# A change to a kernel

A Trainium2 kernel in raw Bass. Each change is traced through the code before it is run; then its result is given, and at the end why.

## The inputs

From the reference program:

~~~python
D_MODEL = 2048
BATCH = 1
SEQ = 512
DEPTH = 1
CHUNK = 64
N_MIXERS = 2
EPS = 1e-6
SSM_EXPAND = 2
D_INNER = SSM_EXPAND * D_MODEL
SSM_HEADDIM = 64
SSM_HEADS = D_INNER // SSM_HEADDIM
SSM_GROUPS = 8
SSM_HEADS_PER_GROUP = SSM_HEADS // SSM_GROUPS
SSM_STATE = 128
SSM_CONV = 4
SSD_CHUNK = CHUNK
CONV_DIM = D_INNER + 2 * SSM_GROUPS * SSM_STATE
SSM_IN = D_INNER + CONV_DIM + SSM_HEADS
DT_MIN = 1e-3
DT_MAX = 1e-1
POOL_EXPAND = 2
D_POOL = POOL_EXPAND * D_MODEL
POOL_WINDOWS = (2, 4, 8, 16)
POOL_GROUPS = len(POOL_WINDOWS)
POOL_GROUP_DIM = D_POOL // POOL_GROUPS
D_MIX = D_MODEL
D_RNN = D_MIX // 2
RNN_BLOCKS = 16
RNN_BLOCK = D_RNN // RNN_BLOCKS
CONV_WIDTH = 4
LRU_C = 8.0
MLA_HEADS = 8
QK_NOPE = 128
QK_ROPE = 64
V_HEAD = 128
D_ATT = MLA_HEADS * V_HEAD
Q_LORA = 512
KV_LORA = 512
ROPE_THETA = 10000.0
Q_BLOCK = 128
IN_SPLITS = (D_RNN, D_RNN, Q_LORA, KV_LORA, QK_ROPE, D_ATT)
D_IN = D_RNN + D_RNN + Q_LORA + KV_LORA + QK_ROPE + D_ATT
ADA_SCALE = 0.5
def setup_inputs(seed=0):
    out = dict(first_inputs(seed))
    for name, value in second_inputs(seed + 1).items():
        if name != "x":
            out[name + "_2"] = value
    return out
def setup_inputs(seed=0):
    import zlib
    import numpy as np
    out = dict(_drawn_inputs(seed))
    spreads = {}
    factors = {'ssm_conv_b': 5.634,
     'b_ada_2': 5.668,
     'conv_b_2': 8.0,
     'b_rg_a_2': 200.0,
     'b_rg_x_2': 64.0,
     'q_a_norm_2': 8.0,
     'w_uq_2': 3.723,
     'kv_a_norm_2': 8.0,
     'q_norm_nope_2': 8.0,
     'q_norm_rope_2': 8.0,
     'k_norm_nope_2': 8.0,
     'k_norm_rope_2': 8.0,
     'w_rg_a_2': 2.772}
    for name, (base, spread) in spreads.items():
        noise = np.random.default_rng([zlib.crc32(name.encode()), seed]).standard_normal(out[name].shape)
        drawn = base * np.exp(spread * noise) if base else spread * noise
        out[name] = __import__('jax').numpy.asarray(drawn.astype(out[name].dtype))
    for name, factor in factors.items():
        out[name] = (out[name] * factor).astype(out[name].dtype)
    return out
~~~

## The kernel

This version passes the check below. Parts that the changes do not touch are left out, as marked.

~~~python
from contextlib import ExitStack
import numpy as np
import concourse.bass as bass
from concourse import mybir
F32 = mybir.dt.float32
F32R = mybir.dt.float32r
I32 = mybir.dt.int32
ALU = mybir.AluOpType
ACT = mybir.ActivationFunctionType
AX_X = mybir.AxisListType.X
P = 128
SEQ = 512
NT = SEQ // P
D = 2048
KB = D // P
# ... lines 16 to 29 left out
UKT = 4
UCOL = 256
UNIT = UKT * UCOL
UPP = KB // UKT
PANELS = 5
GU = PANELS * UPP
KR_UNITS = KB // UKT
ADA = 3 * D
# ... lines 38 to 45 left out
RNN_BLOCKS = 8
# ... lines 47 to 56 left out
TKT, TCOL = 2, 512
# ... lines 58 to 61 left out
OUT_PANELS = D // TCOL
# ... lines 63 to 65 left out
U_RNN = U_OUT1 + OUT_PANELS * OUT1_UPP
RNN_PANELS, QKV_PANELS, GA_PANELS = 8, 4, 4
U_QKV = U_RNN + RNN_PANELS * UPP
# ... lines 69 to 72 left out
U_END = U_OUT2 + OUT_PANELS * OUT2_UPP
# ... lines 74 to 77 left out
ROUND = 1.5 * 2 ** 23
PI32 = 3.1415925
TURN = (6.28125, 2.0 ** -9 - 2.0 ** -16, 2 * np.pi - 6.28125 - 2.0 ** -9 + 2.0 ** -16)
X_BANKS = 6
X_EARLY = 5
# ... lines 83 to 89 stand in the diff
Q_BANKS, K_BANKS = (4, 2), (3, 4)
def tile_bank(g, t):
    return t % 2 if g else FIRST_BANKS[t]
def head_and_rows(k):
    return k % 2, k // 2
# ... lines 95 to 102 left out
        self.eng, self.sem, self.n, self.base = eng, sem, 0, 0
    def done(self, instruction):
        instruction.then_inc(self.sem, 1)
        self.n += 1
# ... lines 107 to 117 left out
def build_program(nc, x, ln_g, final_g, ssm_w_in, ssm_conv_w, ssm_conv_b, ssm_dt_bias, ssm_a_log, ssm_d,
# ... lines 119 to 121 left out
    ctx = ExitStack()
    with ctx:
        sem_names = {}
        def sem(name):
            assert name not in sem_names
            sem_names[name] = ctx.enter_context(nc.semaphore(name))
            return sem_names[name]
        def sb(name, shape, dt=F32, scope=ctx):
            return scope.enter_context(nc.sbuf_tensor(name, shape, dt))
        cs_rows = nc.dram_tensor("cs_rows", (HEADS, SEQ), F32).ap()
        y_rows = nc.dram_tensor("y_rows", (D_INNER, SEQ), F32).ap()
        x1_rows = nc.dram_tensor("x1_rows", (SEQ, D), F32).ap()
        ada_part = nc.dram_tensor("ada_part", (P, ADA), F32).ap()
        ps = ctx.enter_context(nc.psum_tensor("ps", [P, 8, 512], F32))
# ... lines 136 to 139 left out
        ones = sb("ones", [P, P])
# ... lines 141 to 148 left out
        scope1 = ExitStack()
# ... lines 150 to 163 left out
        scope_x = ExitStack()
        xt = sb("xt", [P, NT, D], F32, scope_x)
        xjunk = sb("xjunk", [P, D], F32, scope_x)
# ... lines 167 to 176 left out
        scope_x.close()
        scope_g = ExitStack()
# ... lines 179 to 195 left out
        gz = sb("gz", [P, GB, SEQ], F32, scope_g)
        yt = sb("yt", [P, GB, SEQ], F32, scope_g)
        scope_g.close()
        scope1.close()
# ... lines 200 to 205 stand in the diff
                   for i in range(1)]
        y_in = sb("y_in", [P, 2, 2, SEQ], F32, scope_o)
        y_parts += [[sb(f"y_{what}{i}", [P, Y_HALF, SEQ], F32R, scope_o) for what in ("hi", "lo")]
                    for i in range(1, 2)]
        x1p = sb("x1p", [P, NT, TCOL], F32, scope_o)
        scope_o.close()
        def y_block(b, low):
            return y_parts[b // Y_HALF][low][:, b % Y_HALF, :]
        scope2 = ExitStack()
        scope_r = ExitStack()
        xr = sb("xr", [P, RNN_BLOCKS, SEQ], F32, scope_r)
        scope_r.close()
        yh_hi = sb("yh_hi", [P, RNN_BLOCKS, SEQ], F32R, scope2)
        ga = sb("ga", [P, RNN_BLOCKS, SEQ], F32, scope2)
        scope_q = ExitStack()
        qkvc = sb("qkvc", [P, 2 * LORA_KB, SEQ], F32, scope_q)
        scope_q.close()
        c_lo = sb("c_lo", [P, 2 * LORA_KB, SEQ], F32R, scope2)
        scope_f = ExitStack()
        gr = sb("gr", [P, RNN_BLOCKS, SEQ], F32, scope_f)
# ... lines 226 to 231 left out
        scope_f.close()
        scope_a = ExitStack()
        c_hi = sb("c_hi", [P, 2 * LORA_KB, SEQ], F32R, scope_a)
        scope_q = ExitStack()
# ... lines 236 to 238 left out
        scope_q.close()
        yh_lo = sb("yh_lo", [P, RNN_BLOCKS, SEQ], F32R, scope_a)
        scope_q = ExitStack()
        kv_even = sb("kv_even", [P, NT, 2, NOPE + VH], F32, scope_q)
        scope_q.close()
        xo = sb("xo", [P, NT, TCOL], F32, scope_a)
        kv_odd = sb("kv_odd", [P, NT, 2, NOPE + VH], F32, scope_a)
        kv_tok = (kv_even, kv_odd)
        scope_q = ExitStack()
        pt_even = sb("pt_even", [P, NT, SEQ], F32, scope_q)
        scope_q.close()
        oo = sb("oo", [P, NT, TCOL], F32, scope_a)
# ... lines 251 to 269 left out
        scope_a.close()
        scope2.close()
        latent_sq = (gd_sq[:], gr[:, 3, :])
        def y2_block(b, low):
            if b < RNN_BLOCKS:
                return (c_hi, c_lo)[low][:, b, :]
            return (yh_hi, yh_lo)[low][:, b - RNN_BLOCKS, :]
        scope_e = ExitStack()
        x1t = sb("x1t", [P, NT, D], F32, scope_e)
# ... lines 279 to 289 stand in the diff
        ra = [ysq[:, i * P:(i + 1) * P].rearrange("p (t n) -> p t n", t=NT) for i in range(3)]
        le = [ysq[:, 3 * P + i * RNN_BLOCKS:3 * P + (i + 1) * RNN_BLOCKS] for i in range(4)]
        scope_e2.close()
        consts_made = sem("consts_made")
        rows_zeroed = sem("rows_zeroed")
# ... lines 295 to 310 left out
        unit_used = sem("unit_used")
# ... lines 312 to 359 left out
        d_bank_freed = sem("d_bank_freed")
        x1_free = sem("x1_free")
        x1_added = sem("x1_added")
        x1_squared = sem("x1_squared")
        x1g_ready = sem("x1g_ready")
        x1g_squared = sem("x1g_squared")
# ... lines 366 to 371 stand in the diff
        gateb_landed = sem("gateb_landed")
        rope_in_landed = sem("rope_in_landed")
        ada_reduced = sem("ada_reduced")
        ada_cols_ready = sem("ada_cols_ready")
        xh_ready = sem("xh_ready")
        h_turned = sem("h_turned")
# ... lines 378 to 383 left out
        f_bank_freed = sem("f_bank_freed")
# ... lines 385 to 440 left out
        def unit_ap(ring, slot, cols_=UCOL):
            return ring[:, slot, 0:UKT * cols_].rearrange("p (k n) -> p k n", k=UKT)
# ... lines 443 to 453 left out
        def _(sp):
            for t in range(NT):
                sp.dma_start(xt[:, t, :], x[0, t * P:(t + 1) * P, :]).then_inc(x_landed[t], 16)
            for h in range(2):
                at = 2 * D_INNER + h * GROUPS * P
                sp.dma_start(unit_ap(w_raw, 0)[:, :, h * P:(h + 1) * P], w_in_rows[:, 0:UKT, at:at + P]
# ... lines 460 to 470 left out
            rows(ROW_SHIFT_B, b_ada_2[0, 0:2 * D].rearrange("(b c) -> b c", c=P))
# ... lines 472 to 483 left out
            def body(g, prev, cur):
                if not cur:
                    return
                for u in range(0 if prev else 1, GU):
# ... lines 488 to 491 left out
                    src = w_in_rows[:, kq * UKT:(kq + 1) * UKT, :]
# ... lines 493 to 521 left out
            def tok_view(ring, slot, n=TCOL):
                return ring[:, slot, 0:TKT * n].rearrange("p (k n) -> p k n", k=TKT)
            w_rows = ssm_w_out[0].rearrange("(k p) n -> p k n", p=P)
            def out1_units(i, us):
                at = i * TCOL
                for u in us:
                    if i == 0 and u < RING:
                        sp.wait_ge(lo_ready, U_OUT1 + u - RING + 1)
                        for k in range(TKT):
                            sp.dma_start(tok_view(w_raw, u)[:, k, :], w_rows[:, u * TKT + k, 0:TCOL]
                                         ).then_inc(raw_landed[u], 16)
                        continue
                    load(i * OUT1_UPP + (U_OUT1 + u - RING + 1), u % RING, tok_view(w_raw, u % RING),
                         w_rows[:, u * TKT:(u + 1) * TKT, at:at + TCOL])
# ... lines 536 to 540 left out
            def load_x1(i):
                at = i * TCOL
# ... lines 543 to 545 left out
                sp.dma_start(x1p[:], x_tok[:, :, at:at + TCOL]).then_inc(x_in_landed, 16)
            def load_ada(k):
# ... lines 548 to 552 left out
                sp.dma_start(y_in[:].rearrange("p j b n -> p (j b n)"), ada_part[:, k * D:(k + 1) * D]
                             ).then_inc(ada_in_landed, 16)
# ... lines 555 to 567 left out
            sp.sem_inc(x1_free, 16)
            sp.dma_start(gateb[:], final_g.partition_broadcast(P)).then_inc(gateb_landed, 16)
            load_x1(0)
            for i in range(1, OUT_PANELS):
# ... lines 572 to 578 left out
            def load_panel(i, unit, col):
                at = col if isinstance(col, int) else sp.snap(col)
                for u in range(UPP):
                    n = unit + u - RING + 1
                    load(n if isinstance(n, int) else sp.snap(n), u % RING, unit_ap(w_raw, u % RING),
                         w2_rows[:, u * UKT:(u + 1) * UKT, bass.ds(at, UCOL)])
            load_panel(0, U_RNN, 0)
            sp.wait_ge(unit_used, U_RNN - OUT1_UPP // 2)
            sp.wait_ge(x1_free, 16 * OUT_PANELS)
# ... lines 588 to 600 stand in the diff
                load_panel(i, i * UPP + U_QKV, i * UCOL + COL_QKV)
            for u in range(KR_UNITS):
                load(U_KR + u - RING + 1, u, unit_ap(w_raw, u, ROPE),
                     w2_rows[:, u * UKT:(u + 1) * UKT, COL_KR:COL_KR + ROPE])
            with sp.Fori(0, GA_PANELS) as i:
# ... lines 606 to 608 left out
            with sp.Fori(0, PAIRS) as i:
                for u in range(4):
                    cols_, rows_ = (2 * QH, uq_rows) if u < 2 else (TCOL, ukv_rows)
# ... lines 612 to 616 left out
            def out2_units(i, us):
                fixed = isinstance(i, int)
                at = i * TCOL if fixed else sp.snap(i * TCOL)
                for u in us:
                    n = i * OUT2_UPP + (U_OUT2 + u - RING + 1)
                    load(n if fixed else sp.snap(n), u % RING, tok_view(w_raw, u % RING),
                         w_rows[:, u * TKT:(u + 1) * TKT, bass.ds(at, TCOL)])
            def out2_rest(i):
                fixed = isinstance(i, int)
                at = i * TCOL if fixed else sp.snap(i * TCOL)
                sp.wait_ge(xo_free, i if fixed else sp.snap(i))
                sp.dma_start(xo[:], x1_tok[:, :, bass.ds(at, TCOL)]).then_inc(xo_landed, 16)
                out2_units(i, range(RING, OUT2_UPP))
            out2_units(0, range(OUT2_UPP))
            sp.wait_ge(unit_used, U_OUT2 + 1)
            sp.dma_start(xo[:], x1_tok[:, :, 0:TCOL]).then_inc(xo_landed, 16)
            out2_units(1, range(RING))
            with sp.Fori(1, OUT_PANELS - 1) as i:
                out2_rest(i)
                out2_units(i + 1, range(RING))
            out2_rest(OUT_PANELS - 1)
        @block.gpsimd
        def _(pool):
# ... lines 640 to 642 left out
            st.done(nc.gpsimd.memset(ones[:], 1.0))
# ... lines 644 to 646 left out
            st.done(nc.gpsimd.affine_select(out=tri[:], in_=ones[:], compare_op=ALU.is_ge, fill=0.0,
                                            base=0, pattern=[[1, P]], channel_multiplier=-1))
            st.done(nc.gpsimd.affine_select(out=halves[:], in_=ones[0:2, :], compare_op=ALU.is_ge, fill=0.0,
# ... lines 650 to 656 left out
            pool.sem_inc(consts_made, 1)
# ... lines 658 to 668 left out
            pool.sem_inc(yt_free, 1)
            def body(g, prev, cur):
# ... lines 671 to 683 left out
                if cur:
                    pool.wait_ge(ada_used, g * KB + KB)
                    pool.dma_start(columns(ada_part, g * ADA_COLS, ADA_COLS), ada_acc[:]).then_inc(ada_stored, 16)
                if prev:
# ... lines 688 to 690 left out
                    pool.sem_inc(yt_free, 1)
            walk(pool, body)
            pool.wait_ge(h_lo_ready, KB)
            pool.wait_ge(x1_free, 16 * (OUT_PANELS + 1))
            st.done(nc.gpsimd.memset(wblk[:], 0.0))
            st.wait()
            pool.sem_inc(gates_free, 1)
            def load_gates(j):
                pool.wait_ge(gates_free, j + 1)
                for kind, w in enumerate((w_rg_a_2, w_rg_x_2)):
# ... lines 701 to 704 left out
            for k, gain in enumerate((q_norm_nope_2, k_norm_nope_2)):
# ... lines 706 to 708 left out
            with pool.Fori(0, RNN_BLOCKS) as j:
                load_gates(j)
            pool.wait_ge(unit_used, U_PAIR)
            pool.wait_ge(rnn_done, RNN_BLOCKS)
# ... lines 713 to 718 left out
            for k, (table, half) in enumerate(((0, 0), (1, 1), (1, 0), (0, 1))):
# ... lines 720 to 740 left out
        def _(act):
# ... lines 742 to 758 left out
            def hi(g, u):
# ... lines 760 to 764 left out
                if not fixed or g or u >= RING:
                    act.wait_ge(unit_used, g * GU + u - RING + 1)
                nc.scalar.activation(w_hi[:, s, :], w_raw[:, s, :], ACT.Copy).then_inc(hi_ready, 1)
# ... lines 768 to 779 left out
            def dt_hi():
                act.wait_ge(dt_landed, 16 * 4)
                nc.scalar.activation(dt_w[:, :, 0, :], dt_raw[:], ACT.Copy).then_inc(dt_w_ready, 1)
# ... lines 783 to 790 left out
            def take_raw(g, j):
                act.wait_ge(unit_used, g * GU + (j + 1) * UPP)
# ... lines 793 to 820 left out
            def z_tanh(g, j):
                act.wait_ge(conv_done, g * 3 + 2 + j)
                act.wait_ge(unit_used, g * GU + (4 + j) * UPP)
# ... lines 824 to 876 left out
            def split_hi(unit, slot, landed):
                act.wait_ge(raw_landed[slot], landed * 16)
                act.wait_ge(unit_used, unit - RING + 1)
                nc.scalar.activation(w_hi[:, slot, :], w_raw[:, slot, :], ACT.Copy).then_inc(hi_ready, 1)
# ... lines 881 to 883 left out
            def y_hi(j):
                for b in (2 * j, 2 * j + 1):
                    if b % 2 == 0:
                        act.wait_ge(y_in_landed[j % 2], 16 * (j // 2 + 1))
                    if b == 0:
                        act.wait_ge(unit_used, U_OUT1 - UPP + 1)
                    if b == 2:
                        act.wait_ge(unit_used, U_OUT1)
                    nc.scalar.activation(y_block(b, 0), y_in[:, j % 2, b % 2, :], ACT.Copy,
# ... lines 893 to 904 left out
            def x1_squares(i):
# ... lines 906 to 914 left out
                act.dma_start(x1_tok[:, :, i * TCOL:(i + 1) * TCOL], x1p[:]).then_inc(x1_free, 16)
# ... lines 916 to 920 left out
            def x1_last_squares():
                i = OUT_PANELS - 1
# ... lines 923 to 936 left out
            x1_squares(0)
            for i in range(1, OUT_PANELS):
                last = i == OUT_PANELS - 1
                for u in range(RING, OUT1_UPP + RING - 2 * last):
# ... lines 941 to 946 stand in the diff
                nc.scalar.activation(r, r, ACT.Sqrt).then_inc(root_done, 1)
            act.wait_ge(x1_rms_ready, 1)
            for t in (2, 3):
                nc.scalar.activation(xh[:, t, 0:TCOL], x1t[:, t, 0:TCOL], ACT.Copy, scale=x1rr[:, t:t + 1]
                                     ).then_inc(xh_half_ready, 1)
            act.wait_ge(ada_cols_ready, 2)
            def modulate(kb):
                act.wait_ge(h_turned, kb + 1)
                if kb >= 4:
                    act.wait_ge(h_lo_ready, kb - 3)
# ... lines 957 to 962 stand in the diff
            make_h_hi(0)
            modulate(1)
            for kb in range(1, KB):
                if kb + 1 < KB:
                    modulate(kb + 1)
                make_h_hi(kb)
                if kb in (3, 7):
                    u = (kb + 1) // UKT + 1
                    split_hi(U_RNN + u, u, landed_before(U_RNN) + 1)
            act.wait_ge(h_turned, KB)
            act.wait_ge(xh_ready, NT * OUT_PANELS - 2)
            for u in range(UPP):
                if u == UPP - 1:
                    for n in range(2):
                        if n:
                            act.wait_ge(unit_used, U_RNN + UPP)
                        else:
                            act.wait_ge(f_bank_done, 1)
                        nc.scalar.activation(xr[:, n, :], ps[:, n, :], ACT.Copy).then_inc(f_bank_freed, 1)
                split_hi(U_RNN + RING + u, u, landed_before(U_RNN) + 2)
# ... lines 983 to 989 left out
            def kr_hi(u):
                act.wait_ge(raw_landed[u], (landed_before(U_KR) + 1) * 16)
                act.wait_ge(unit_used, U_KR + u - RING + 1)
                nc.scalar.activation(unit_ap(w_hi, u, 2 * ROPE)[:, :, 0:ROPE], unit_ap(w_raw, u, ROPE), ACT.Copy
                                     ).then_inc(hi_ready, 1)
            def make_c_hi(b):
                at = b + ROW_QA
                nc.scalar.activation(c_hi[:, bass.ds(b, 1), :].rearrange("p o n -> p (o n)"),
                                     qkvc[:, bass.ds(b, 1), :].rearrange("p o n -> p (o n)"), ACT.Copy,
                                     scale=cols[:, bass.ds(at, 1)]).then_inc(c_hi_ready, 1)
            def panels(part, unit, count, dst, lru=None, first=0):
                with act.Fori(first, count) as i:
                    for u in range(UPP):
                        if part == 3 and not first and u == 1:
                            act.wait_ge(latent_added, 2)
                            make_c_hi(i)
                        if u == UPP - 1:
                            act.wait_ge(f_bank_done, i + (part * 4 + 1))
                            nc.scalar.activation(dst[:, bass.ds(i * 2, 1), :], ps[:, 0:1, :], ACT.Copy
                                                 ).then_inc(f_bank_freed, 1)
                            act.wait_ge(unit_used, i * UPP + (unit + UPP))
                            nc.scalar.activation(dst[:, bass.ds(i * 2 + 1, 1), :], ps[:, 1:2, :], ACT.Copy
                                                 ).then_inc(f_bank_freed, 1)
                            if lru is not None:
                                act.wait_ge(var_ready, i + (lru + 1))
                                nc.scalar.activation(lt[4][:], lt[4][:], ACT.Sqrt).then_inc(dev_ready, 1)
                        if part == 2 and first:
# ... lines 1017 to 1019 left out
                        if part == 3 and first and u == 0:
                            act.wait_ge(rnn_done, RNN_BLOCKS - 1)
                            for b in range(LORA_KB - 1, 2 * LORA_KB - 1):
                                make_c_hi(b)
                        if lru is None:
# ... lines 1025 to 1037 left out
            panels(0, U_RNN, 4, xr, first=1)
            panels(1, U_RNN + 16, 4, gr)
            panels(2, U_QKV, 3, qkvc, 0)
            panels(2, U_QKV, 4, qkvc, 0, first=3)
            for u in range(RING):
                split_hi(U_GA + u, u, landed_before(U_GA) + 1)
                if u in (0, 2):
                    part = u // 2
                    if part:
                        act.wait_ge(latent_added, part)
                    else:
                        act.wait_ge(rnn_done, NT)
                        act.wait_ge(f_bank_freed, 2 * (RNN_PANELS + QKV_PANELS + 1))
                    nc.scalar.activation(gr[:, 0:LORA_KB, :], qkvc[:, part * LORA_KB:(part + 1) * LORA_KB, :], ACT.Square
# ... lines 1052 to 1056 left out
            act.wait_ge(rnn_done, RNN_BLOCKS)
# ... lines 1058 to 1060 left out
            def read_tile(g, t):
# ... lines 1062 to 1064 left out
                else:
                    act.wait_ge(unit_used, U_PAIR + g * 4 + t // 4 * 2 + 2)
                if t < 4:
# ... lines 1068 to 1071 left out
                    nc.scalar.activation(q_tok[:, t, :, :].rearrange("p h n -> p (h n)"), acc, ACT.Copy,
# ... lines 1073 to 1075 left out
                else:
                    r = rskv[:, t - 4:t - 3]
                    nc.scalar.activation(kv_tok[g % 2][:, t - 4, :, :].rearrange("p h n -> p (h n)"),
                                         ps[:, bank, :], ACT.Copy, scale=r)
# ... lines 1080 to 1083 left out
            def make_y2_hi(b):
                src = xr[:, b, :] if b < RNN_BLOCKS else ga[:, b - RNN_BLOCKS, :]
                if b >= RNN_BLOCKS:
                    act.wait_ge(head_read, b - RNN_BLOCKS + 1)
                    act.wait_ge(y2_lo_ready, b - RNN_BLOCKS + 1)
                nc.scalar.activation(y2_block(b, 0), src, ACT.Copy).then_inc(y2_hi_ready, 1)
            def turned(g):
# ... lines 1091 to 1110 left out
                nc.scalar.activation(qpt[:], ps[:, qpe_bank(g), :], ACT.Copy).then_inc(qk_ready, 1)
# ... lines 1112 to 1155 left out
            nc.scalar.activation(mask_r[:], maskn[:], ACT.Copy).then_inc(mask_ready, 1)
# ... lines 1157 to 1166 left out
            def out2_panel(i, last, first=0):
# ... lines 1168 to 1171 left out
                if last:
                    for t in range(NT):
                        act.wait_ge(o_ready, i + t + 1)
                        act.dma_start(out_tok[:, t, i * TCOL:(i + 1) * TCOL], oo[:, t, :]).then_inc(out_stored, 16)
                    return
                act.wait_ge(o_ready, i + 1)
                act.dma_start(out_tok[:, :, bass.ds(i * TCOL, TCOL)], oo[:]).then_inc(out_stored, 16)
# ... lines 1179 to 1182 left out
            act.wait_ge(out_stored, 16 * (OUT_PANELS + NT))
        @block.vector
        def _(dve):
# ... lines 1186 to 1219 left out
            def lo(g, u):
                s = u % RING
                dve.wait_ge(hi_ready, g * GU + u + 1)
                nc.vector.tensor_tensor(w_lo[:, s, :], w_raw[:, s, :], w_hi[:, s, :].bitcast(F32),
                                        ALU.subtract).then_inc(lo_ready, 1)
# ... lines 1225 to 1392 left out
            def body(g, prev, cur):
# ... lines 1394 to 1397 left out
                for u in range(GU):
# ... lines 1399 to 1414 left out
                    if prev and u == 0:
                        if not cur:
                            dve.wait_ge(z_acc_freed, 2 * GROUPS - 1)
                            dve.sem_inc(d_bank_freed, NT)
# ... lines 1419 to 1450 left out
            def split_lo(unit, slot):
                dve.wait_ge(hi_ready, unit + 1)
                nc.vector.tensor_tensor(w_lo[:, slot, :], w_raw[:, slot, :], w_hi[:, slot, :].bitcast(F32),
                                        ALU.subtract).then_inc(lo_ready, 1)
            def out1_lo(i, u):
                split_lo(i * OUT1_UPP + (U_OUT1 + u), u % RING)
            def y_lo(j):
                for b in (2 * j, 2 * j + 1):
                    dve.wait_ge(y_hi_ready, b + 1)
                    nc.vector.scalar_tensor_tensor(y_block(b, 1), y_in[:, j % 2, b % 2, :],
                                                   cols[:, ROW_NORM + b:ROW_NORM + b + 1],
                                                   y_block(b, 0).bitcast(F32), ALU.mult, ALU.subtract
# ... lines 1463 to 1482 left out
            def x1_panel(i):
                dve.wait_ge(x_in_landed, i * 16 + 16)
                for t in range(NT):
                    if t < NT - 1:
                        dve.wait_ge(d_bank_done, i * (NT - 1) + t + 1)
                    else:
                        dve.wait_ge(unit_used, i * OUT1_UPP + (U_OUT1 + OUT1_UPP))
# ... lines 1490 to 1492 left out
                    dve.sem_inc(d_bank_freed, 1)
                    if i == OUT_PANELS - 1:
                        if t == 0:
                            dve.wait_ge(unit_used, U_RNN - OUT1_UPP // 2)
                        nc.vector.tensor_tensor(xh[:, t, LAST_X1:], x1p[:, t, :], gateb[:, LAST_X1:], ALU.mult
                                                ).then_inc(x1g_ready, 1)
            def x1_gain(i):
                if i == 0:
                    dve.wait_ge(gateb_landed, 16)
                for t in range(NT):
                    dve.wait_ge(x1_squared, i * NT + (t + 1))
                    nc.vector.tensor_tensor(x1p[:, t, :], x1p[:, t, :], gateb[:, i * TCOL:(i + 1) * TCOL], ALU.mult
                                            ).then_inc(x1g_ready, 1)
            def x1_sum(i):
                dve.wait_ge(x1g_squared, i * NT + NT)
                for k, s_ in enumerate((x1ss, x1gs)):
                    part = x1_part[:, k, :]
                    if i == 0:
                        ins = nc.vector.tensor_copy(s_, part)
                    else:
                        ins = nc.vector.tensor_tensor(s_, s_, part, ALU.add)
# ... lines 1514 to 1520 left out
            def ada_cols(k):
                dve.wait_ge(ada_reduced, k + 1)
                col = (shc, scc)[k]
                at = (ROW_SHIFT_B, ROW_SCALE_B)[k]
                nc.vector.scalar_tensor_tensor(col, ps[:, 7, k * KB:(k + 1) * KB], float(k), cols[:, at:at + KB], ALU.add, ALU.add
                                               ).then_inc(ada_cols_ready, 1)
            for i in range(1, OUT_PANELS):
                dve.wait_ge(x1_summed, i)
                for u in range(RING, OUT1_UPP + RING):
# ... lines 1530 to 1535 stand in the diff
                    out1_lo(i, u)
# ... lines 1537 to 1543 stand in the diff
            st.done(nc.vector.tensor_scalar(x1rr, x1ss, EPS / D, EPS * EPS, ALU.mult, ALU.add))
            st.done(mean_eps(x1rs, x1ss, D))
            dve.wait_ge(x1g_squared, NT * OUT_PANELS)
# ... lines 1547 to 1556 stand in the diff
                if c == OUT_PANELS - 1 and t == 0:
                    dve.wait_ge(x1_free, 16 * (OUT_PANELS + 1))
                src = x1t[:, t, at] if c < OUT_PANELS - 1 else xh[:, t, at]
# ... lines 1560 to 1568 stand in the diff
                if kb < KB - 8:
                    scale_x1(kb // 4 + 2, kb % 4)
                dve.wait_ge(h_hi_ready, kb + 1)
                nc.vector.tensor_tensor(h_lo[:, kb, :], h_mod[:, kb % 4, :], h_hi[:, kb, :].bitcast(F32),
                                        ALU.subtract).then_inc(h_lo_ready, 1)
                if kb in (UKT, 2 * UKT):
# ... lines 1575 to 1585 stand in the diff
                st.done(nc.vector.tensor_copy(lconst[:, k, :], cols[:, ROW_CONV2_W + 8 * k:ROW_CONV2_W + 8 * k + 8]))
            st.done(nc.vector.tensor_copy(lconst[:, 4, :], cols[:, ROW_CONV2_B:ROW_CONV2_B + 8]))
            for k, at in ((5, ROW_RG_A), (6, ROW_RG_X)):
                st.done(nc.vector.tensor_scalar(lconst[:, k, :], cols[:, at:at + 8], 0.5, None, ALU.mult))
            lam = cols[:, ROW_LRU:ROW_LRU + 8]
# ... lines 1591 to 1623 left out
            for part in TURN:
                st.wait()
                st.done(nc.vector.scalar_tensor_tensor(ra[0][:], ra[1][:], -part, ra[0][:], ALU.mult, ALU.add))
# ... lines 1627 to 1636 left out
            def kr_lo(u):
                dve.wait_ge(hi_ready, U_KR + u + 1)
                w = unit_ap(w_hi, u, 2 * ROPE)
                nc.vector.tensor_tensor(w[:, :, ROPE:], unit_ap(w_raw, u, ROPE), w[:, :, 0:ROPE].bitcast(F32),
                                        ALU.subtract).then_inc(lo_ready, 1)
            def make_c_lo(b):
# ... lines 1643 to 1645 left out
                nc.vector.scalar_tensor_tensor(c, src, cols[:, bass.ds(at, 1)], hi_.bitcast(F32),
                                               ALU.mult, ALU.subtract).then_inc(c_lo_ready, 1)
            def panels(unit, count, lru=None, first=0, conv=True, late=None):
                steps = LRU_STEPS - (0 if conv else CONV_STEPS) + (0 if late is None else LATE_STEPS)
                with dve.Fori(first, count) as i:
                    if lru is not None:
# ... lines 1652 to 1656 left out
                    for u in range(UPP):
                        if unit == U_QKV and first and u == 3:
                            kr_lo(u)
                        if lru is not None and u == 3:
                            lru_tail(xb, gb, n)
                        if lru is not None and conv and u == 0:
# ... lines 1663 to 1672 left out
                        if late is not None and u == 2:
                            late()
                        if lru is not None and u == 1:
                            lru_logs(gb, n)
                if lru is not None:
# ... lines 1678 to 1690 left out
            def lru_logs(gb, n):
# ... lines 1692 to 1698 left out
                nc.vector.scalar_tensor_tensor(lt[4][:], lt[1][:], 2.0, lt[3][:], ALU.mult, ALU.subtract
# ... lines 1700 to 1710 left out
                nc.vector.tensor_tensor(lt[4][:], lt[4][:], lt[5][:], ALU.subtract).then_inc(var_ready, 1)
# ... lines 1712 to 1722 left out
            for u in range(RING):
# ... lines 1724 to 1726 left out
                if u in (1, 3):
                    part = u // 2
                    dve.wait_ge(latent_squared, part + 1)
# ... lines 1730 to 1733 left out
            dve.wait_ge(unit_used, U_GA)
            nc.vector.tensor_copy(ysq[:], ps[:, 2, :]).then_inc(kr_taken, 1)
            def kr_sums():
# ... lines 1737 to 1751 left out
                dve.sem_inc(root_asked, 1)
# ... lines 1753 to 1787 left out
            def k_sums(g):
# ... lines 1789 to 1795 left out
                dve.sem_inc(root_asked, 1)
# ... lines 1797 to 1926 left out
            dve.sem_inc(z_bank_freed, NT)
            for b in range(KB - 2, KB):
                make_y2_lo(b)
            dve.sem_inc(out_stored, 16)
            def out2_panel(i, last, first=0):
                for u in range(first, OUT2_UPP):
                    if u == OUT2_UPP - 1:
                        dve.wait_ge(xo_landed, i * 16 + 16)
                        dve.wait_ge(out_stored, i * 16 + 16)
                        for t in range(NT):
                            if t < NT - 1:
                                dve.wait_ge(z_bank_done, i * (NT - 1) + t + 1)
                            else:
                                dve.wait_ge(unit_used, i * OUT2_UPP + (U_OUT2 + OUT2_UPP))
# ... lines 1941 to 1947 left out
                        if not last:
                            dve.wait_ge(o_ready, i + 1)
                            dve.sem_inc(xo_free, 1)
# ... lines 1951 to 1957 left out
        def _(pe):
# ... lines 1959 to 1969 left out
            def keep_running(turns):
                for _ in range(turns):
                    nc.tensor.transpose(ps[:, 1, 0:P], ident[:], ident[:])
# ... lines 1973 to 2025 left out
            def project(g, u):
# ... lines 2027 to 2041 left out
                for n in range(2):
                    for k in range(UKT):
                        kb = kq * UKT + k
# ... lines 2045 to 2049 left out
                        if first and p == 0 and n == 0 and kb < 2 * UKT - X_EARLY:
                            turn_block(X_EARLY + kb)
                mm.then_inc(unit_used, 1)
# ... lines 2053 to 2081 left out
            def body(g, prev, cur):
                gp = g - 1
                for u in range(GU):
# ... lines 2085 to 2088 left out
                    if not prev and u < 2:
                        for kb in range((u + 2) * UKT, (u + 3) * UKT):
# ... lines 2091 to 2107 left out
            def tok_unit(unit_wait, slot, n, lhs, kb0, first, last, freed=None, done=None):
                pe.wait_ge(lo_ready, unit_wait)
                for t in range(NT):
                    if first and freed is not None:
# ... lines 2112 to 2117 left out
                    if last and done is not None and t < NT - 1:
                        mm.then_inc(done, 1)
                mm.then_inc(unit_used, 1)
            def blocks(tensors):
                return [lambda b, a=a: a[:, b, :] for a in tensors]
            def out1_unit(i, u):
                pe.wait_ge(y_lo_ready, (u + 1) * TKT)
                tok_unit(i * OUT1_UPP + (U_OUT1 + u + 1), u % RING, TCOL,
                         [lambda b: y_block(b, 0), lambda b: y_block(b, 1)], u * TKT,
                         u == 0, u == OUT1_UPP - 1,
                         lambda t: pe.wait_ge(d_bank_freed, i * NT + t + 1), d_bank_done)
            walk(pe, body)
            for u in range(len(LAST_SCAN), OUT1_UPP):
                if u == Y_HALF // TKT + 3:
                    pe.wait_ge(y_squared, 2)
                    for t in range(NT):
                        mm = nc.tensor.matmul(ps[:, 4, t:t + 1], ysq[:, t * P:(t + 1) * P], ones[:, 0:1],
                                              start=True, stop=True)
                    mm.then_inc(ysq_summed, 1)
                out1_unit(0, u)
            def ada_piece(k):
                pe.wait_ge(ada_in_landed, 16 * (k + 1))
                for b in range(KB):
# ... lines 2141 to 2148 stand in the diff
                    nc.tensor.transpose(ps[:, 6, 0:P], ident[:], ident[:])
            for i in range(1, OUT_PANELS):
                for u in range(OUT1_UPP):
                    out1_unit(i, u)
# ... lines 2153 to 2159 stand in the diff
                if kb == 0:
                    pe.wait_ge(xh_half_ready, 2)
                if kb >= 4:
                    pe.wait_ge(h_lo_ready, kb - 3)
# ... lines 2164 to 2167 left out
            def first_panel(u):
                pe.wait_ge(lo_ready, U_RNN + u + 1)
                for n in range(2):
                    if u == 0:
                        pe.wait_ge(f_bank_freed, n + 1)
                    for k in range(UKT):
                        kb = u * UKT + k
# ... lines 2175 to 2178 left out
                        if n == 0 and kb + UKT < KB:
                            turn_x1(kb + UKT)
                    if n == 0 and u == UPP - 1:
                        mm.then_inc(f_bank_done, 1)
                mm.then_inc(unit_used, 1)
            for kb in range(UKT):
# ... lines 2185 to 2196 stand in the diff
                        pe.wait_ge(lo_ready, i * UPP + (unit + u + 1))
                        for n in range(2):
                            if u == 0:
                                pe.wait_ge(f_bank_freed, i * 2 + (part * 8 + n + 1))
                            for k in range(UKT):
                                kb = u * UKT + k
# ... lines 2203 to 2207 left out
                        mm.then_inc(unit_used, 1)
                        if lru is not None and u == 1:
# ... lines 2210 to 2216 left out
            panels(0, U_RNN, 4, first=1)
            panels(1, U_RNN + 16, 4)
            panels(2, U_QKV, 4, 0)
            for u in range(KR_UNITS):
                pe.wait_ge(lo_ready, U_KR + u + 1)
                for k in range(UKT):
                    kb = u * UKT + k
# ... lines 2224 to 2229 left out
                mm.then_inc(unit_used, 1)
# ... lines 2231 to 2235 left out
            def sum_latents():
                for part in range(2):
                    pe.wait_ge(latent_added, part + 1)
                    for t in range(NT):
                        mm = nc.tensor.matmul(ps[:, 6, part * NT + t:part * NT + t + 1],
                                              latent_sq[part][:, t * P:(t + 1) * P], ones[:, 0:1], start=True, stop=True)
# ... lines 2242 to 2246 left out
            def turn_kpe():
# ... lines 2248 to 2253 left out
                pe.sem_inc(pe_turned, 1)
            def tile(g, t):
# ... lines 2256 to 2262 left out
                elif t == 1:
                    pe.wait_ge(gates_free, RNN_BLOCKS + 1)
                elif t == 4:
                    pe.wait_ge(f_bank_freed, 34)
                    pe.wait_ge(latent_rms_ready, 1)
                n = 2 * QH if q else TCOL
# ... lines 2269 to 2277 left out
                else:
                    mm.then_inc(unit_used, 2)
            def score(p, j):
# ... lines 2281 to 2286 left out
                for h, bank in enumerate(banks):
# ... lines 2288 to 2291 left out
                for h, bank in enumerate(banks):
# ... lines 2293 to 2315 left out
            def turn_q_tok(g):
# ... lines 2317 to 2319 left out
                for h, bank in enumerate(Q_BANKS):
# ... lines 2321 to 2341 left out
            def out2_tiles(count):
                for _ in range(count):
# ... lines 2344 to 2354 left out
                    if t == NT - 1:
                        mm.then_inc(unit_used, 1)
# ... lines 2357 to 2458 left out
~~~

## The check

Each version is built for the chip and then run in the instruction-level simulator with its race detector on. The run must end, and the outputs must be finite and agree with the reference within bounds. A version can fail by a data race, a semaphore race, a deadlock, NaN or inf, wrong values, a read of memory that it has not written, or a refusal by the build. The simulator fills memory that was never written with NaN and refuses most reads of bytes that still belong to an earlier tile.

## Change 1, to the kernel above

~~~diff
--- before.py
+++ after.py
@@ -83,7 +83,7 @@
 LAST_SCAN = (1, 2, 4, 5, 7, 8, 10, 11, 13)
 ADA_AT = 6
 LAST_X1 = (OUT_PANELS - 1) * TCOL
-GATE_BANKS = (2, 3, 6, 7)
+GATE_BANKS = (0, 1, 2, 3)
 Z_BANK = (2, 6)
 ADA_SLOTS = (*range(1, 14), 15, 18, 19)
 FIRST_BANKS = (2, 4, 3, 5, 0, 1, 6, 7)
@@ -200,6 +200,9 @@
         gateb = sb("gateb", [P, D])
         rope_t = sb("rope_t", [P, 2, NT, ROPE // 2])
         lconst = sb("lconst", [P, 8, RNN_BLOCKS])
+        scope_w = ExitStack()
+        ones_r = sb("ones_r", [P, P], F32R, scope_w)
+        scope_w.close()
         kr_tok = sb("kr_tok", [P, NT, ROPE])
         scope_o = ExitStack()
         y_parts = [[sb(f"y_{what}{i}", [P, Y_HALF, SEQ], F32R, scope_o) for what in ("hi", "lo")]
@@ -279,11 +282,14 @@
         xh = sb("xh", [P, NT, D], F32, scope_e)
         scope_e.close()
         scope_e2 = ExitStack()
-        sb("under_gate", [P, RNN_BLOCKS * SEQ], F32, scope_e2)
+        sb("under_gate", [P, 9 * D], F32, scope_e2)
         gate_in = sb("gate_in", [P, D], F32, scope_e2)
-        sb("under_h_mod", [P, 2 * NT * D + 2 * KB * SEQ - RNN_BLOCKS * SEQ - D], F32, scope_e2)
+        gate_hi = sb("gate_hi", [P, D], F32R, scope_e2)
+        gate_lo = sb("gate_lo", [P, D], F32R, scope_e2)
+        sb("under_h_mod", [P, 2 * NT * D + 2 * KB * SEQ - 12 * D], F32, scope_e2)
         h_mod = sb("h_mod", [P, 4, SEQ], F32, scope_e2)
-        sb("under_x1p", [P, NT * TCOL], F32, scope_e2)
+        gate_kept = sb("gate_kept", [P, 2, 512], F32, scope_e2)
+        sb("under_x1p", [P, NT * TCOL - D // 2], F32, scope_e2)
         rt_i = sb("rt_i", [P, NT], I32, scope_e2)
         rt_f = sb("rt_f", [P, NT], F32, scope_e2)
         invf = sb("invf", [P, ROPE // 2], F32, scope_e2)
@@ -366,6 +372,7 @@
         x1_summed = sem("x1_summed")
         x1t_landed = sem("x1t_landed")
         ada_in_landed = sem("ada_in_landed")
+        gate_split = sem("gate_split")
         gate_summed = sem("gate_summed")
         x1_rms_ready = sem("x1_rms_ready")
         xh_half_ready = sem("xh_half_ready")
@@ -588,13 +595,13 @@
             for t in range(NT):
                 sp.dma_start(x1t[:, t, 0:D - TCOL], x1_rows[t * P:(t + 1) * P, 0:D - TCOL]
                              ).then_inc(x1t_landed, 16)
+            sp.wait_ge(unit_used, U_RNN - 6)
+            sp.dma_start(gate_in[:], ada_part[:, 2 * D:]).then_inc(ada_in_landed, 16)
             sp.dma_start(rt_i[:], positions_2[0].rearrange("(t p) -> p t", p=P),
                          allow_slow_non_contiguous=True).then_inc(rope_in_landed, 16)
             sp.dma_start(invf[:], inv_freq.partition_broadcast(P)).then_inc(rope_in_landed, 16)
             sp.wait_ge(x1g_ready, NT * OUT_PANELS)
             sp.dma_start(gateb[:], b_ada_2[0, 2 * D:].partition_broadcast(P)).then_inc(gateb_landed, 16)
-            sp.wait_ge(xh_ready, NT * OUT_PANELS - 2)
-            sp.dma_start(gate_in[:], ada_part[:, 2 * D:]).then_inc(ada_in_landed, 16)
             with sp.Fori(1, RNN_PANELS) as i:
                 load_panel(i, i * UPP + U_RNN, i * UCOL)
             with sp.Fori(0, QKV_PANELS) as i:
@@ -941,6 +948,10 @@
                     out1_hi(i, u)
                 if not last:
                     x1_squares(i)
+            act.wait_ge(ada_in_landed, 16 * 3)
+            act.wait_ge(unit_used, U_RNN - 4)
+            nc.scalar.activation(ones_r[:], ones[:], ACT.Copy)
+            nc.scalar.activation(gate_hi[:], gate_in[:], ACT.Copy).then_inc(gate_split, 1)
             x1_last_squares()
             act.wait_ge(root_asked, 2)
             for r in (x1rr, x1rs):
@@ -957,6 +968,8 @@
                 nc.scalar.activation(h_mod[:, kb % 4, :], ps[:, 4 + kb % 4, :], ACT.Identity,
                                      bias=shc[:, kb:kb + 1], scale=scc[:, kb:kb + 1]).then_inc(h_mod_ready, 1)
             def make_h_hi(kb):
+                if kb == UKT:
+                    act.wait_ge(gate_summed, 1)
                 act.wait_ge(h_mod_ready, kb + 1)
                 nc.scalar.activation(h_hi[:, kb, :], h_mod[:, kb % 4, :], ACT.Copy).then_inc(h_hi_ready, 1)
             modulate(0)
@@ -1530,6 +1543,11 @@
                     if i == 1 and u == RING + ADA_AT + 2:
                         ada_cols(0)
                     if u == OUT1_UPP + RING - (2 if i == OUT_PANELS - 1 else 1):
+                        if i == OUT_PANELS - 1:
+                            dve.wait_ge(gate_split, 1)
+                            dve.wait_ge(unit_used, U_RNN - 2)
+                            nc.vector.tensor_tensor(gate_lo[:], gate_in[:], gate_hi[:].bitcast(F32), ALU.subtract
+                                                    ).then_inc(gate_split, 1)
                         x1_panel(i)
                         if i == OUT_PANELS - 1:
                             break
@@ -1537,7 +1555,6 @@
                 if i < OUT_PANELS - 1:
                     x1_gain(i)
                     x1_sum(i)
-            dve.sem_inc(f_bank_freed, 2)
             dve.wait_ge(x1_squared, NT * OUT_PANELS)
             st.done(nc.vector.tensor_tensor(x1ss, x1ss, x1_part[:, 0, :], ALU.add))
             st.wait()
@@ -1547,10 +1564,10 @@
             st.done(nc.vector.tensor_tensor(x1gs, x1gs, x1_part[:, 1, :], ALU.add))
             st.wait()
             nc.vector.scalar_tensor_tensor(x1rr, x1gs, 1.0 / D, x1rr, ALU.mult, ALU.add).then_inc(root_asked, 1)
-            ada_cols(1)
             dve.wait_ge(root_done, NT + 2)
             dve.wait_ge(x1t_landed, 16 * NT)
             nc.vector.reciprocal(x1rr, x1rr).then_inc(x1_rms_ready, 1)
+            ada_cols(1)
             dve.wait_ge(x1_rms_ready, 1)
             def scale_x1(c, t):
                 at = slice(c * TCOL, (c + 1) * TCOL)
@@ -1560,9 +1577,15 @@
                 nc.vector.tensor_scalar(xh[:, t, at], src, x1rr[:, t:t + 1], None, ALU.mult).then_inc(xh_ready, 1)
             for t in range(2):
                 scale_x1(0, t)
-            for t in range(NT):
+            dve.wait_ge(gate_summed, 1)
+            for n in range(2):
+                nc.vector.tensor_copy(gate_kept[:, n, :], ps[:, GATE_BANKS[n], :]).then_inc(f_bank_freed, 1)
+            for t in range(2):
                 scale_x1(1, t)
             for kb in range(KB):
+                if kb == 1:
+                    for t in range(2, NT):
+                        scale_x1(1, t)
                 if kb == 4:
                     dve.wait_ge(root_done, NT + 3)
                     st.done(nc.vector.reciprocal(x1rs, x1rs))
@@ -1575,11 +1598,12 @@
                     split_lo(U_RNN + kb // UKT + 1, kb // UKT + 1)
             for u in range(UPP):
                 split_lo(U_RNN + RING + u, u)
-            dve.wait_ge(gate_summed, 1)
+            dve.wait_ge(f_bank_freed, 2)
             dve.wait_ge(gateb_landed, 32)
             for j, b in enumerate(GATE_BANKS):
                 at = slice(j * 512, (j + 1) * 512)
-                st.done(nc.vector.tensor_tensor(gateb[:, at], gateb[:, at], ps[:, b, :], ALU.add))
+                st.done(nc.vector.tensor_tensor(gateb[:, at], gateb[:, at],
+                                                gate_kept[:, j, :] if j < 2 else ps[:, b, :], ALU.add))
             st.wait()
             dve.sem_inc(gate_summed, 1)
             for k in range(TAPS):
@@ -2141,8 +2165,6 @@
                     mm = nc.tensor.matmul(ps[:, 7, k * KB + b:k * KB + b + 1],
                                           y_in[:, b // 8, b // 4 % 2, b % 4 * P:(b % 4 + 1) * P], ones[:, 0:1],
                                           start=True, stop=True)
-                    if k and b % 2:
-                        keep_running(1)
                 mm.then_inc(ada_reduced, 1)
             def keep_running(turns):
                 for _ in range(turns):
@@ -2153,7 +2175,14 @@
                     if i == 1 and u == ADA_AT:
                         ada_piece(0)
             ada_piece(1)
-            keep_running(12)
+            pe.wait_ge(gate_split, 2)
+            pe.wait_ge(d_bank_freed, NT * (OUT_PANELS + 1))
+            for j, b in enumerate(GATE_BANKS):
+                for part in (gate_hi, gate_lo):
+                    mm = nc.tensor.matmul(ps[:, b, :], ones_r[:], part[:, j * 512:(j + 1) * 512],
+                                          start=part is gate_hi, stop=part is gate_lo)
+            mm.then_inc(gate_summed, 1)
+            keep_running(4)
             pe.wait_ge(ada_cols_ready, 2)
             def turn_x1(kb):
                 pe.wait_ge(xh_ready, kb // 4 * NT + 2)
@@ -2185,12 +2214,7 @@
                 turn_x1(kb)
             for u in range(UPP):
                 first_panel(u)
-            pe.wait_ge(ada_in_landed, 16 * 3)
             pe.wait_ge(h_lo_ready, KB)
-            pe.wait_ge(d_bank_freed, NT * (OUT_PANELS + 1))
-            for j, b in enumerate(GATE_BANKS):
-                mm = nc.tensor.matmul(ps[:, b, :], ones[:], gate_in[:, j * 512:(j + 1) * 512], start=True, stop=True)
-            mm.then_inc(gate_summed, 1)
             def panels(part, unit, count, lru=None, first=0):
                 with pe.Fori(first, count) as i:
                     for u in range(UPP):
~~~

### Trace

1. The diff in order.
- `GATE_BANKS` becomes (0, 1, 2, 3).
- `ones_r` (F32R) is added in a closed scope, under `kr_tok`.
- The overlay `scope_e2` is re-cut: `gate_in` moves, and `gate_hi`, `gate_lo` and `gate_kept` are added.
- Semaphore `gate_split` is added.
- SP issues the `gate_in` DMA after `unit_used >= U_RNN - 6` instead of after `xh_ready`.
- ACT writes `ones_r` and `gate_hi`, and `make_h_hi(4)` waits for `gate_summed`.
- DVE writes `gate_lo`. The plain `f_bank_freed` increment of 2 is replaced by two copies into `gate_kept`. `ada_cols(1)` and some `scale_x1` calls move. The final gate addition reads `gate_kept` for banks 0 and 1.
- PE does the gate matmuls before the turns, as eight F32R matmuls. Some `keep_running` calls go.

2. Overlay offsets, in floats per partition from the common base. D_INNER/128 = 32 blocks gives Y_HALF = 16, so one part is 16*512 = 8192. `scope_o`: y hi0 0–8192, lo0 8192–16384, `y_in` 16384–18432, hi1 18432–26624, lo1 26624–34816, `x1p` 34816–36864. `scope_e2`: 9*2048 = 18432, so `gate_in` is 18432–20480 (hi blocks 16–19), `gate_hi` 20480–22528 (20–23), `gate_lo` 22528–24576 (24–27). The filler is 32768 - 24576 = 8192, so `h_mod` stays at 32768–34816. `gate_kept` is 34816–35840, and the last filler 2048 - 1024 keeps `rt_i` where it was. The total does not grow.

3. Are the y blocks dead when they are overwritten? Each last-panel unit reads blocks 2u and 2u+1, and OUT1_UPP = 16. `unit_used` U_RNN-6 means u = 0..9 are done, blocks 0–19. U_RNN-4 covers blocks to 23 and U_RNN-2 covers blocks to 27. The three waits match the three tiles exactly. The places of `h_hi` and `h_lo` are in left-out lines; the new wait in `make_h_hi` at kb = 4 fits `h_hi` lying from 16384, where block 4 begins at 18432.

4. Can the new waits form a cycle? `load_panel(0, ...)` stands before the gate DMA and needs at most `lo_ready` U_RNN. DVE makes units U_RNN and U_RNN+1 before u = 18, where it waits for `gate_split`. ACT has issued both high halves by then, and its DMA condition needs only PE progress to U_RNN-6. PE then finishes U_RNN, DVE runs `x1_panel(3)`, and `d_bank_freed` reaches 4 + 16 = 20. PE's `gate_split >= 2` comes from ACT then DVE. No cycle appears.

5. Are operands and banks proper? `ones_r` and the gate halves are F32R, written by ACT and DVE, and each matmul is 512 wide, one bank. `start` on `gate_hi` and accumulation on `gate_lo` stay within one bank at a time, so the Trainium skill's PSUM rule on a group's first matmul is kept. `first_panel` waits for `f_bank_freed` 1 and 2, now supplied by the copies from banks 0 and 1. ACT's first increment needs `f_bank_done`, which follows both waits, so DVE's wait for 2 cannot be met by ACT. `keep_running(4)` writes bank 6 and the turns use 4–7, away from the gate banks.

6. Does moving the `gate_in` DMA keep `ada_in_landed` sound? The three DMAs on it are `load_ada(0)`, `load_ada(1)` and `gate_in`, 16 each. PE's waits are `pe.wait_ge(ada_in_landed, 16 * (k + 1))`: 16 for piece 0 and 32 for piece 1. PE calls `ada_piece(1)` only after the whole `out1_unit` loop, at U_RNN. Before the change SP waited for `xh_ready` 14. DVE wrote those `xh` tiles after `ada_cols(1)`, which waits for `ada_reduced` 2, hence after PE had passed the wait for 32.

7. After the change SP waits only for `unit_used` U_RNN-6. That value does not imply PE's wait for piece 1: six more units precede that wait. If piece 1 were at, say, 16 + 12 = 28, four early completions of `gate_in` would lift the semaphore to 32, and PE could read `y_in` with part of piece 1 missing. The DMA page of the Trainium skill describes exactly this: two DMAs in flight on one semaphore let a wait pass early, and completion is not FIFO per issuing engine. The SP lines around `load_ada` are left out, but the printed waiters on this semaphore are PE's and ACT's new 48, and neither PE's wait for 32 nor ACT's for 48 precedes the issue. ACT's 48 is the total and is sound.

8. Is `x1p` free when `gate_kept` is written? `x1_free` starts at 16 and `x1_squares(0..2)` add three stores, giving 64; the 80 awaited elsewhere needs a fourth store, that of the last panel. `x1_panel(3)` puts the gained product into `xh`, so the raw panel is in `x1p`; the storing line is left out. DVE's `x1_free` wait for 80 comes in `scale_x1(3, 0)` at kb = 4, while the copies to 34816–35840, which are `x1p[:, 0:2]`, come before the kb loop. `gate_summed`, `x1_squared` and `root_done` follow ACT's and PE's work, not a DMA's completion. This is a second suspect: a DMA read of `x1p` against a DVE write.

9. Other places. ACT's `ones_r` copy has no increment, but `gate_hi`'s increment follows on the strict FIFO engine. `gate_lo` reads `gate_hi` after `gate_split` 1. The moved `ada_cols(1)` still precedes PE's wait for `ada_cols_ready` 2, and neither `root_done` nor `x1t_landed` depends on it.

10. Two faults stand. The shared count on `ada_in_landed` is met first, at `ada_piece(1)`: increments of `gate_in` are unordered with the wait for 32. The overlap of `gate_kept` with the last `x1p` store comes later and rests on a left-out store line. The forecast is a semaphore race, with a data race as the next candidate.

Verdict before the run: it fails with a semaphore race (chance of passing: 10 in 100).

### Result

The version failed with a data race.

~~~text
RaceCondition: Single-core race (core 0)
READ(xh) without proper synchronization with prior op WRITE(xh) which is DVE instruction #1464, but this READ is only synchronized with DVE instructions through #1463.
Prior Instruction I-4064 : DVE TensorScalarPtr out=[dt.float32@xh_set+6656:[[8192, 128], [1, 512]]] in=[dt.float32@x1t_set+6656:[[8192, 128], [1, 512]], dt.float32@small_set+63:[[64, 128], [1, 1]]] op0=AluOpType.mult reverse0=False op1=AluOpType.bypass reverse1=False apply_transpose=False is_tensor_scalar_addr=False is_scalar_tensor_tensor=False is_tensor_tensor_scan=False negate_second_output=False  update:S[xh_ready]++1
Current Instruction I-8643 :  PE Matmult out=[dt.float32@ps_set+2432:[[4096, 128], [1, 128]]] in=[dt.float32@ident_set:[[128, 128], [1, 128]], dt.float32@xh_set+6656:[[8192, 128], [1, 128]]] start_tensor_calc=True stop_tensor_calc=True is_transpose=True tile_size=(128, 128) tile_position=(0, 0)  update:S[h_turned]++1
~~~

## Trying a fix

The message names a PE transpose, I-8643, reading `xh` at 6656 = 3*2048 + 512: row tile 3, column chunk 1, so `turn_x1(4)`. The write is DVE #1464, `scale_x1(1, 3)`; PE is ordered only after #1463. PE waits for `xh_ready` 6, meant as two tiles of chunk 0 plus four of chunk 1. The change's `if kb == 1:` puts off tiles 2 and 3 of chunk 1, but at kb = 0 `scale_x1(2, 0)` still runs. The order is (1, 0) = 3, (1, 1) = 4, (2, 0) = 5, (1, 2) = 6, (1, 3) = 7. A repair must finish chunk 1 before chunk 2 adds to the count. Putting off `scale_x1(2, 0)` too keeps the change's early `h_lo` block 0; a larger wait would tie PE to chunk 2.

~~~diff
--- before.py
+++ after.py
@@ -1587,8 +1587,9 @@
                     for t in range(2, NT):
                         scale_x1(1, t)
+                    scale_x1(2, 0)
                 if kb == 4:
                     dve.wait_ge(root_done, NT + 3)
                     st.done(nc.vector.reciprocal(x1rs, x1rs))
-                if kb < KB - 8:
+                if 0 < kb < KB - 8:
                     scale_x1(kb // 4 + 2, kb % 4)
                 dve.wait_ge(h_hi_ready, kb + 1)
~~~

Chunk 1 now ends at count 6, chunk 2 at 10 and chunk 3 at 14, as the waits of `turn_x1` and ACT's 14 require. At kb = 0 DVE waits only for `h_hi_ready` 1, which needs chunk 0 alone, so no cycle appears. No space changes. A later fault may still show: `gate_kept` is read after `h_lo_ready` reaches KB, when left-out tiles may reuse its bytes. The early copies and the wait for 32 ran unreported, which favours a pass. Chance of passing: 70 in 100.

The patched version passed the check.

The run confirms the cure in the simulator; the patched version was not run on a chip. With `scale_x1(2, 0)` after `scale_x1(1, 3)`, the thresholds 6, 10 and 14 again close chunks 1, 2 and 3. What is given up is one chunk 2 scaling at kb = 0, now at kb = 1; the change's early `h_lo` block 0 stays. The new order was not the only repair, as "must" in the try suggests: a wait for 7 at chunk 1 would also cover `scale_x1(1, 3)`, but PE would then also wait for one tile of chunk 2. The forecast's worry about `gate_kept` rested on left-out tiles, and no report bore it out.

## Why change 1 failed

A count tells a consumer how many increments came, not which tiles they stand for, so the producer's order is part of the wait's meaning. The rule is in the code's own threshold, `kb // 4 * NT + 2`. Before the change all four `scale_x1(1, t)` came ahead of the kb loop. The Trainium skill's architecture page says engines run in parallel and order only through semaphores, so a chip may read stale `xh` too (not run).

The trace in hindsight. No step counted `xh_ready` in the new order; step 6 named it only for SP's old wait. Step 1 noted that "some `scale_x1` calls move", and step 9, "Other places", passed over them. Setting the printed wait of `turn_x1` beside the loop's first `scale_x1` call would have shown the slip.

Steps 7 and 10 took the absence of a printed wait before the `gate_in` DMA as proof of a semaphore race met first. The hazard is real in general, but an increment that a wait did not count is safe when it is ordered after the increments that the wait counted, and the printed lines leave that order open. The patched version keeps those lines and the check did not object; whether a chip is safe there is not settled by that.

Step 8's suspect, `gate_kept` over `x1p`, also stands in the patched version without a report, so it was not this failure. Which bytes the last store reads stands in left-out lines, so step 10 could not count it as a fault that stands.

To carry over. When a change reorders writes that share one counting semaphore, list the increments in the new order and check for each consumer threshold that all the tiles which only that wait covers come at or before that count.
